# A change to a kernel

A Trainium2 kernel in Tile. Each change is traced through the code before it is run; then its result is given, and at the end why.

## The inputs

From the reference program:

~~~python
D_MODEL = 1024
BATCH = 1
SEQ = 256
DEPTH = 4
N_MIXERS = 3
N_LAYERS_A = (DEPTH + 2) // 3
N_LAYERS_B = (DEPTH + 1) // 3
N_LAYERS_C = DEPTH // 3
HEAD_DIM = 64
ROT_DIM = HEAD_DIM // 4
ROPE_THETA = 500000.0
NORM_EPS = 1e-6
NEG_INF = -1e30
Q_BLOCK = 128
DIFF_HEADS = D_MODEL // (2 * HEAD_DIM)
DIFF_QK_WIDTH = DIFF_HEADS * 2 * HEAD_DIM
DIFF_V_DIM = 2 * HEAD_DIM
DIFF_SUBLN_EPS = 1e-5
MOBA_HEADS = D_MODEL // HEAD_DIM
MOBA_BLOCK = 256
MOBA_TOPK = 3
NSA_HEADS = D_MODEL // HEAD_DIM
NSA_GROUPS = NSA_HEADS // 4
NSA_REP = NSA_HEADS // NSA_GROUPS
NSA_Q_BLOCK = 64
CMP_LEN = 32
CMP_STRIDE = 16
CMP_HIDDEN = 4 * HEAD_DIM
SLC_BLOCK = 64
SLC_TOPK = 16
WINDOW = 512
FORCED_SCORE = 1e9
NSA_KV_WIDTH = NSA_GROUPS * HEAD_DIM
NSA_IN_WIDTH = NSA_HEADS * HEAD_DIM + 6 * NSA_KV_WIDTH + 3 * NSA_HEADS
D_FF = 2816
kernel_name = "hybrid_diff_moba_nsa_macaron_trunk"
_drawn_inputs = setup_inputs
def setup_inputs(seed: int = 0) -> dict:
    key = jax.random.key(seed)
    ks = jax.random.split(key, 15)
    def nrm(k, shape):
        return jax.random.normal(k, shape, jnp.float32)
    def w(k, shape, fan_in):
        return nrm(k, shape) * fan_in ** -0.5
    return {
        "x": nrm(ks[0], (BATCH, SEQ, D_MODEL)),
        "norm_g": 1.0 + 0.05 * nrm(ks[1], (DEPTH, 6, D_MODEL)),
        "ffn_w_in": w(ks[2], (DEPTH, 2, D_MODEL, 2 * D_FF), D_MODEL),
        "ffn_w_out": w(ks[3], (DEPTH, 2, D_FF, D_MODEL), D_FF),
        "diff_w_in": w(ks[4], (N_LAYERS_A, D_MODEL, 3 * DIFF_QK_WIDTH), D_MODEL),
        "diff_w_out": w(ks[5], (N_LAYERS_A, DIFF_HEADS * DIFF_V_DIM, D_MODEL), DIFF_HEADS * DIFF_V_DIM),
        "diff_lambda": 0.1 * nrm(ks[6], (N_LAYERS_A, 4, HEAD_DIM)),
        "diff_subln": 1.0 + 0.05 * nrm(ks[7], (N_LAYERS_A, DIFF_V_DIM)),
        "moba_w_in": w(ks[8], (N_LAYERS_B, D_MODEL, 3 * MOBA_HEADS * HEAD_DIM), D_MODEL),
        "moba_w_out": w(ks[9], (N_LAYERS_B, MOBA_HEADS * HEAD_DIM, D_MODEL), MOBA_HEADS * HEAD_DIM),
        "nsa_w_in": w(ks[10], (N_LAYERS_C, D_MODEL, NSA_IN_WIDTH), D_MODEL),
        "nsa_w_out": w(ks[11], (N_LAYERS_C, NSA_HEADS * HEAD_DIM, D_MODEL), NSA_HEADS * HEAD_DIM),
        "nsa_cmp_pe": 0.2 * nrm(ks[12], (N_LAYERS_C, 2, CMP_LEN, HEAD_DIM)),
        "nsa_cmp_w1": w(ks[13], (N_LAYERS_C, 2, CMP_LEN * HEAD_DIM, CMP_HIDDEN), CMP_LEN * HEAD_DIM),
        "nsa_cmp_w2": w(ks[14], (N_LAYERS_C, 2, CMP_HIDDEN, HEAD_DIM), CMP_HIDDEN),
    }
def setup_inputs(seed=0):
    import zlib
    import numpy as np
    out = dict(_drawn_inputs(seed))
    spreads = {}
    factors = {}
    for name, (base, spread) in spreads.items():
        noise = np.random.default_rng([zlib.crc32(name.encode()), seed]).standard_normal(out[name].shape)
        drawn = base * np.exp(spread * noise) if base else spread * noise
        out[name] = jnp.asarray(drawn.astype(out[name].dtype))
    for name, factor in factors.items():
        out[name] = (out[name] * factor).astype(out[name].dtype)
    return out
~~~

## The kernel

This version passes the check below. Parts that the changes do not touch are left out, as marked.

~~~python
import math
from contextlib import ExitStack
import numpy as np
import concourse.bass as bass
import concourse.tile as tile
from concourse import mybir
F32 = mybir.dt.float32
F32R = mybir.dt.float32r
AF = mybir.ActivationFunctionType
ALU = mybir.AluOpType
AX = mybir.AxisListType
PSUM = bass.MemoryType.PSUM
P = 128
S = 256
NT = S // P
D = 1024
KD = D // P
DEPTH = 4
DH = 64
NPAIR = D // P
D_FF = 2816
ROT = 16
NORM_EPS = 1e-6
SUBLN_EPS = 1e-5
NEG = -1e30
SCALE = DH ** -0.5
NSA_IN = 2608
CMP_LEN = 32
CMP_STRIDE = 16
NC_CMP = S // CMP_STRIDE - 1
CMP_HID = 256
NGRP = 4
IN_NAMES = ["x", "norm_g", "ffn_w_in", "ffn_w_out", "diff_w_in", "diff_w_out", "diff_lambda",
            "diff_subln", "moba_w_in", "moba_w_out", "nsa_w_in", "nsa_w_out", "nsa_cmp_pe",
            "nsa_cmp_w1", "nsa_cmp_w2", "rope"]
class Trunk:
    def __init__(self, tc, ctx, a):
        self.tc, self.nc, self.a = tc, tc.nc, a
        pool = lambda name, bufs, **k: ctx.enter_context(tc.tile_pool(name=name, bufs=bufs, **k))
# ... lines 40 to 46 left out
        self.tp = pool("tp", 2, space=PSUM)
        self.yy = pool("yy", 4, space=PSUM)
# ... lines 49 to 51 left out
    def consts(self):
        nc, c = self.nc, self.const
        self.h = []
        for t in range(NT):
            h = c.tile([P, D], F32, name=f"h{t}")
            nc.sync.dma_start(h, self.a["x"][0, t * P:(t + 1) * P, :])
            self.h.append(h)
        self.ident = c.tile([P, P], F32, name="ident")
# ... lines 60 to 62 left out
        self.negh = c.tile([P, 1], F32, name="negh")
        nc.gpsimd.memset(self.negh, -0.5)
    def attn_consts(self):
        nc, c = self.nc, self.const
        self.mask = c.tile([P, S], F32, name="mask")
# ... lines 68 to 70 left out
        self.cmask = c.tile([P, NT, CMP_STRIDE], F32, name="cmask")
# ... lines 72 to 76 left out
        self.seen = c.tile([P, 1], F32, name="seen")
# ... lines 78 to 80 left out
        self.rope_t = c.tile([P, NT, 2 * ROT], F32, name="rope_t")
        nc.sync.dma_start(self.rope_t, self.a["rope"].rearrange("(t p) c -> p t c", p=P))
    def stat(self, n=1):
        self.n += 1
        return self.small.tile([P, n], F32, tag=f"st{n}", name=f"st{self.n}", bufs=8)
    def power(self, v, n=1):
        r = self.stat(n)
        src = self.negh if n == 1 else self.negh.to_broadcast([P, n])
        self.nc.gpsimd.tensor_tensor(r, v, src, op=ALU.pow)
        return r
    def unit(self, W, r0, nk, c0, w, home=None):
        nc = self.nc
        self.n += 1
        raw = self.raw.tile([P, nk, w], F32, tag="raw", name=f"raw{self.n}")
        nc.sync.dma_start(raw, W[r0:r0 + nk * P, c0:c0 + w].rearrange("(k p) n -> p k n", p=P))
        return self.split_unit(raw, nk, w, home or self.wt)
    def split_unit(self, raw, nk, w, home):
        nc = self.nc
        hi = home.tile([P, nk, w], F32R, tag="hi", name=f"hi{self.n}")
        lo = home.tile([P, nk, w], F32R, tag="lo", name=f"lo{self.n}")
        for k in (slice(0, nk // 2), slice(nk // 2, nk)):
            self.hilo(raw[:, k], hi[:, k], lo[:, k])
        return hi, lo, nk, w
    def product(self, out, x, units, first=True, last=True, cols=None):
        nc = self.nc
        steps = []
        for kt, (hi, lo, nk, w) in units:
            s = slice(0, w) if cols is None else cols
            for k in range(nk):
                steps += [(x[0][:, kt + k, :], hi[:, k, s]), (x[0][:, kt + k, :], lo[:, k, s]),
                          (x[1][:, kt + k, :], hi[:, k, s])]
        for i, (l, r) in enumerate(steps):
            nc.tensor.matmul(out, l, r, start=first and i == 0, stop=last and i == len(steps) - 1)
    def hilo(self, src, hi, lo):
        self.nc.scalar.copy(hi, src)
        self.nc.vector.tensor_tensor(lo, src, hi.bitcast(F32), op=ALU.subtract)
    def bcast_row(self, row, tag):
        self.n += 1
        g = self.work.tile([P, row.shape[-1]], F32, tag=tag, name=f"{tag}{self.n}")
        self.nc.sync.dma_start(g, row[None, :].to_broadcast([P, row.shape[-1]]))
        return g
    def halves(self):
        return [(b, slice(b * 512, b * 512 + 512)) for b in range(2)]
    def scaled(self, t, g):
        self.n += 1
        x = self.work.tile([P, D], F32, tag="xg", name=f"xg{self.n}", bufs=2)
        for _, s in self.halves():
            self.nc.vector.tensor_tensor(x[:, s], self.h[t][:, s], g[:, s], op=ALU.mult)
        return x
    def xturn(self, x, b, X):
        self.n += 1
        tp = self.tp.tile([P, 4, P], F32, tag="tp", name=f"tpx{self.n}")
        for k in range(4):
            self.nc.tensor.transpose(tp[:, k, :], x[:, (4 * b + k) * P:(4 * b + k + 1) * P], self.ident)
        self.hilo(tp, X[0][:, 4 * b:4 * b + 4, :], X[1][:, 4 * b:4 * b + 4, :])
    def xtiles(self):
        self.n += 1
        return [self.xp.tile([P, KD, P], F32R, tag=tag, name=f"{tag}{self.n}") for tag in ("xh", "xl")]
    def rms(self, t):
        return self.power(self.mean_square([self.h[t][:, s] for _, s in self.halves()], 1.0))
    def mean_square(self, parts, f):
        nc = self.nc
        v = None
        for x in parts:
            self.n += 1
            junk = self.work.tile([P, 512], F32, tag="junk", name=f"junk{self.n}")
# ... lines 147 to 155 left out
    def finish(self, t, y, gpost, half, x=None, gg=None):
# ... lines 157 to 160 left out
        X = None
        if x is not None:
            yx = self.work.tile([P, D], F32, tag="yg", name=f"yx{n}")
            X = self.xtiles()
            for b, s in self.halves():
                nc.vector.tensor_tensor(yx[:, s], y[b], gg[:, s], op=ALU.mult)
            for b, s in self.halves():
                nc.vector.scalar_tensor_tensor(x[:, s], yx[:, s], r, x[:, s], op0=ALU.mult, op1=ALU.add)
                self.xturn(x, b, X)
        yg = self.work.tile([P, D], F32, tag="yg", name=f"yg{n}")
        for b, s in self.halves():
            nc.vector.tensor_tensor(yg[:, s], y[b], gpost[:, s], op=ALU.mult)
        for b, s in self.halves():
            nc.vector.scalar_tensor_tensor(self.h[t][:, s], yg[:, s], r, self.h[t][:, s], op0=ALU.mult, op1=ALU.add)
        return X and (X, self.rms(t))
    def out_product(self, t, y, x, units, first, last):
        for _ in self.out_steps(y, x, units, first, last):
            pass
    def out_steps(self, y, x, units, first, last):
        nc = self.nc
        steps = [(kt + k, u, k) for kt, u in units for k in range(u[2])]
        for i, (kt, (hi, lo, _, _), k) in enumerate(steps):
            f, l = first and i == 0, last and i == len(steps) - 1
            for b in range(2):
                s = slice(b * 512, b * 512 + 512)
                nc.tensor.matmul(y[b], x[0][:, kt, :], hi[:, k, s], start=f, stop=False)
                nc.tensor.matmul(y[b], x[0][:, kt, :], lo[:, k, s], start=False, stop=False)
            for b in range(2):
                s = slice(b * 512, b * 512 + 512)
                nc.tensor.matmul(y[b], x[1][:, kt, :], hi[:, k, s], start=False, stop=l)
            yield
    def ybanks(self, t):
        self.n += 1
        return [self.yy.tile([P, 512], F32, tag="yy", name=f"y{self.n}_{t}_{b}") for b in range(2)]
    def ffn(self, l, f, X, ahead, end):
        nc = self.nc
        with self.tc.tile_pool(name=f"ffn{l}{f}", bufs=2, reuse_waits="tile") as pool, \
                self.tc.tile_pool(name=f"wo{l}{f}", bufs=3, reuse_waits="tile") as wo:
            w_in, w_out = self.a["ffn_w_in"][l, f], self.a["ffn_w_out"][l, f]
            chunks = [(c, min(512, D_FF - c)) for c in range(0, D_FF, 512)]
            y = [None, None]
            G = {}
            def in_units(c0, w):
                if w == 512:
                    return [(0, self.unit(w_in, 0, 4, c0, w)), (4, self.unit(w_in, 512, 4, c0, w))]
                return [(0, self.unit(w_in, 0, 8, c0, w))]
            def gate_up(j):
# ... lines 208 to 212 left out
                for which, t in order:
                    ps = self.mm.tile([P, 512], F32, tag="mm", name=f"ps{l}{f}_{j}_{which}{t}")
                    self.product(ps[:, :w], X[t][0], uu if which else ug)
                    if which == 0:
                        sl[t] = pool.tile([P, 512], F32, tag="sl", name=f"sl{l}{f}_{j}_{t}")
                        nc.scalar.activation(sl[t][:, :w], ps[:, :w], AF.Silu, scale=X[t][1])
                    else:
                        g = pool.tile([P, 512], F32, tag="g", name=f"g{l}{f}_{j}_{t}")
# ... lines 221 to 223 left out
            def turn(j, t):
                n = chunks[j][1] // P
                g = G.pop((j, t))
                tp = self.tp.tile([P, 4, P], F32, tag="tp", name=f"tpg{l}{f}_{j}_{t}")
                for k in range(n):
                    nc.tensor.transpose(tp[:, k, :], g[:, k * P:(k + 1) * P], self.ident)
                gh = pool.tile([P, 4, P], F32R, tag="gh", name=f"gh{l}{f}_{j}_{t}", bufs=3)
                gl = pool.tile([P, 4, P], F32R, tag="gl", name=f"gl{l}{f}_{j}_{t}", bufs=3)
                self.hilo(tp[:, :n], gh[:, :n], gl[:, :n])
                G[j, t] = (gh, gl)
            def out_units(j):
                c0, w = chunks[j]
                return [(k, self.unit(w_out, c0 + k * P, 2, 0, D, wo)) for k in range(0, w // P, 2)]
            def out(j, t, units):
                if y[t] is None:
                    y[t] = self.ybanks(t)
                self.out_product(t, y[t], G.pop((j, t)), units, j == 0, j == len(chunks) - 1)
            last = len(chunks) - 1
            for j in range(len(chunks)):
                gate_up(j)
                if j == last:
                    ahead()
                turn(j, 0)
# ... lines 247 to 249 left out
                turn(j, 1)
                if j == last:
                    u2 = out_units(j)
                    out(j, 0, u2)
                    end(0, y[0])
                if j:
                    out(j - 1, 1, u)
                if j == last:
                    out(j, 1, u2)
                    end(1, y[1])
    def attention(self, l, _, X, ahead, end):
        kind, j = l % 3, l // 3
        with self.tc.tile_pool(name=f"attn{l}", bufs=2, reuse_waits="tile") as pool:
            self.pool = pool
            self.qT = pool.tile([P, NPAIR, S], F32, name=f"qT{l}", bufs=1)
            self.kT = pool.tile([P, NPAIR, 2, S], F32, name=f"kT{l}", bufs=1)
            self.nc.gpsimd.memset(self.kT, 0.0)
            self.oT = []
            for t in range(NT):
                oh = pool.tile([P, KD, P], F32R, name=f"oh{l}_{t}", bufs=1)
                ol = pool.tile([P, KD, P], F32R, name=f"ol{l}_{t}", bufs=1)
                self.oT.append((oh, ol))
            w_out = self.a[("diff_w_out", "moba_w_out", "nsa_w_out")[kind]][j]
            units = {}
            y = [None, None]
            def load(k):
                units[k] = (k, self.unit(w_out, k * P, 2, 0, D))
            def out(t, ks, first, last):
                if y[t] is None:
                    pool, tag = ((self.mm, "mm"), (self.yy, "yy"))[t]
                    self.n += 1
                    y[t] = [pool.tile([P, 512], F32, tag=tag, name=f"y{self.n}_{t}_{b}") for b in range(2)]
                return self.out_steps(y[t], self.oT[t], [units[k] for k in ks], first, last)
            def early():
                load(0)
                load(2)
                yield
                for i, _ in enumerate(out(0, (0, 2), True, False)):
                    while i < 3 and ("o", i + 1) not in self.done:
                        yield
                    yield
            self.done = set()
            main, side, quota = getattr(self, ("diff", "moba", "nsa")[kind])(l, j, X, early)
            self.main = main
            for s, _ in enumerate(side):
                for _ in range(quota(s)):
                    next(main, None)
# ... lines 297 to 301 left out
            if kind == 0:
                self.drain(out(1, (0, 2), True, False))
                self.subln()
            self.drain(out(0, (4, 6), False, True))
            end(0, y[0])
            self.drain(out(1, (4, 6) if kind == 0 else (0, 2, 4, 6), kind != 0, True))
            end(1, y[1])
    def until(self, *marks):
        while not self.done.issuperset(marks):
            next(self.main)
    def drain(self, g):
        for _ in g:
            pass
    def chunk(self, W, X, c0, w, nk, take):
        units = []
        def load():
            units.extend((k, self.unit(W, k * P, nk, c0, w)) for k in range(0, KD, nk))
        def run(t):
            self.n += 1
            ps = self.mm.tile([P, 512], F32, tag="mm", name=f"pw{self.n}")
            yield from self.steps(ps[:, :w], X[t][0], units)
            self.flush(take(t, ps[:, :w]))
            yield
        return load, run
    def flush(self, later=None):
        if self.later:
            self.later()
        self.later = later
    def steps(self, out, x, units, first=True, last=True):
        nc = self.nc
        todo = [(kt + k, u, k) for kt, u in units for k in range(u[2])]
        for i, (kt, (hi, lo, _, w), k) in enumerate(todo):
            nc.tensor.matmul(out, x[0][:, kt, :], hi[:, k, :], start=first and i == 0, stop=False)
            nc.tensor.matmul(out, x[0][:, kt, :], lo[:, k, :], start=False, stop=False)
            nc.tensor.matmul(out, x[1][:, kt, :], hi[:, k, :], start=False, stop=last and i == len(todo) - 1)
            yield
    def natural(self, ps, r, heads, dup=1):
        self.n += 1
        x = self.pool.tile([P, heads, dup, DH], F32, tag="nat", name=f"nat{self.n}")
        src = ps.rearrange("p (h d) -> p h d", d=DH)
        for i in range(dup):
            self.nc.scalar.activation(x[:, :, i, :], src, AF.Copy, scale=r)
        return x
    def rope(self, x, t):
        g = self.nc.gpsimd
        n, half = x.shape[1], ROT // 2
        self.n += 1
        s = self.pool.tile([P, n, ROT], F32, tag="rot", name=f"rot{self.n}", bufs=1)
        tab = lambda a, b: self.rope_t[:, t, None, a:b].to_broadcast([P, n, b - a])
        g.tensor_tensor(s[:, :, :half], x[:, :, half:ROT], tab(ROT, ROT + half), op=ALU.mult)
        g.tensor_tensor(s[:, :, half:], x[:, :, :half], tab(ROT + half, 2 * ROT), op=ALU.mult)
        g.tensor_tensor(x[:, :, :ROT], x[:, :, :ROT], tab(0, ROT), op=ALU.mult)
        g.tensor_tensor(x[:, :, :ROT], x[:, :, :ROT], s, op=ALU.add)
    def flip(self, x):
        self.n += 1
        tp = self.tp.tile([P, 4, P], F32, tag="tp", name=f"tpf{self.n}")
        for k in range(4):
            self.nc.tensor.transpose(tp[:, k, :], x[:, k * P:(k + 1) * P], self.ident)
        return tp
    def take_q(self, c, X):
        def take(t, ps):
            x = self.natural(ps, X[t][1], 8)
            self.rope(x[:, :, 0, :], t)
            def later():
                tp = self.flip(x.rearrange("p h u d -> p (h u d)"))
                self.nc.scalar.copy(self.qT[:, 4 * c:4 * c + 4, t * P:(t + 1) * P], tp)
                self.done.add(("q", c, t))
            return later
        return take
    def put_k(self, x, i0, t):
        tp = self.flip(x)
        s = slice(t * P, (t + 1) * P)
        self.nc.vector.tensor_copy(self.kT[:DH, i0:i0 + 4, 0, s], tp[:DH])
        self.nc.scalar.copy(self.kT[DH:, i0:i0 + 4, 1, s], tp[DH:])
    def take_k(self, c, X):
        def take(t, ps):
            x = self.natural(ps, X[t][1], 8)
            self.rope(x[:, :, 0, :], t)
            def later():
                self.put_k(x.rearrange("p h u d -> p (h u d)"), 4 * c, t)
                self.done.add(("k", c, t))
            return later
        return take
    def scores(self, i, kt, t):
        nc = self.nc
        nk = P * (t + 1)
        self.n += 1
        ps = self.yy.tile([P, 2, nk], F32, tag="yy", name=f"sc{self.n}")
        nc.tensor.matmul(ps, self.qT[:, i, t * P:(t + 1) * P], self.kT[:, kt, :, :nk], start=True, stop=True)
        e = self.pool.tile([P, 2, nk], F32, tag=f"e{t}", name=f"e{self.n}", bufs=3)
        top, tot = self.stat(2), self.stat(2)
        for c in range(2):
            nc.vector.tensor_tensor_reduce(e[:, c, :], ps[:, c, :], self.mask[:, S - nk:], -SCALE, 3e38,
                                           op0=ALU.add, op1=ALU.min, accum_out=top[:, c:c + 1])
        for c in range(2):
            nc.scalar.activation(e[:, c, :], e[:, c, :], AF.Exp, scale=-1.0, bias=top[:, c:c + 1],
                                 accum_out=tot[:, c:c + 1])
        r = self.stat(2)
        nc.vector.reciprocal(r, tot)
        return e, tot, r
    def turned(self, a0, a1):
        nc = self.nc
        self.n += 1
        tp = self.tp.tile([P, 4, P], F32, tag="tp", name=f"tpp{self.n}")
        for b, x in enumerate((a0, a1[:, :P], a1[:, P:])):
            nc.tensor.transpose(tp[:, b, :], x, self.ident)
        aT = self.pool.tile([P, 3, P], F32, tag="aT", name=f"aT{self.n}", bufs=3)
        (nc.scalar.copy if self.n % 2 else nc.vector.tensor_copy)(aT, tp[:, :3, :])
        return aT
    def pipeline(self, jobs, lag=2):
        held = {}
        for s in range(len(jobs) + lag):
            if s >= lag:
                held[s - lag] = jobs[s - lag][1](held[s - lag])
            yield
            if s < len(jobs):
                held[s] = jobs[s][0]()
            yield
            if s >= lag:
                jobs[s - lag][2](held.pop(s - lag))
            yield
    def mix(self, i, kt, v, marks, vmarks=(), coef=None, first=True, last=True, more=None):
        nc = self.nc
        def begin():
            self.until(*marks)
            e = []
            for t in range(NT):
                p, _, r = self.scores(i, kt, t)
                if coef is not None:
                    nc.vector.tensor_tensor(r, r, coef[t], op=ALU.mult)
                for c in range(2):
                    nc.vector.tensor_scalar(p[:, c, :], p[:, c, :], r[:, c:c + 1], None, op0=ALU.mult)
                e.append(p)
            return e
        def turn(e):
            return [self.turned(e[0][:, c, :], e[1][:, c, :]) for c in range(2)]
        def end(aT):
            self.until(*vmarks)
            if first:
                self.n += 1
                self.o = self.yy.tile([P, S], F32, tag="yy", name=f"o{self.n}")
            o = self.o
            if more:
                more(o)
            for c in range(2):
                nc.tensor.matmul(o, v(0, c), aT[c][:, :2, :], start=first and c == 0, stop=False,
                                 skip_group_check=True)
                nc.tensor.matmul(o[:, P:], v(1, c), aT[c][:, 2, :], start=False, stop=last and c == 1,
                                 skip_group_check=True)
            if last:
                for t in range(NT):
                    oh, ol = self.oT[t]
                    self.hilo(o[:, t * P:(t + 1) * P], oh[:, i, :], ol[:, i, :])
                self.done.add(("o", i))
        return begin, turn, end
    def moba(self, l, j, X, early):
        nc = self.nc
        W = self.a["moba_w_in"][j]
        vz = self.pool.tile([P, NT, NPAIR, 3, DH], F32, name=f"vz{l}", bufs=1)
        nc.gpsimd.memset(vz, 0.0)
        def take_v(c):
            def take(t, ps):
                src = ps.rearrange("p (i e d) -> p i e d", e=2, d=DH)
                nc.scalar.activation(vz[:, t, 4 * c:4 * c + 4, 0:3:2, :], src, AF.Copy, scale=X[t][1])
                self.done.add(("v", c, t))
            return take
        def job(i):
            return self.mix(i, i, lambda kt, c: vz[:, kt, i, c:c + 2, :].rearrange("p u d -> p (u d)"),
                            *self.marks(i))
        return self.three(W, X, take_v, [job(i) for i in range(NPAIR)], early)
    def marks(self, i):
        c = i // 4
        return [(x, c, t) for x in "qk" for t in range(NT)], [("v", c, t) for t in range(NT)]
    def three(self, W, X, take_v, jobs, early):
        qkv = [[self.chunk(W, X, c * 512, 512, 4, self.take_q(c, X)),
                self.chunk(W, X, D + c * 512, 512, 4, self.take_k(c, X)),
                self.chunk(W, X, 2 * D + c * 512, 512, 4, take_v(c))] for c in range(2)]
        def main():
            (lq, q), (lk, k), (lv, v) = qkv[1]
            yield from q(0)
            lk()
            yield from q(1)
            yield from k(0)
            lv()
            yield from k(1)
            yield from v(0)
            yield from v(1)
            yield from early()
        (lq, q), (lk, k), (lv, v) = qkv[0]
        lq()
        lk()
        self.drain(q(0))
        self.drain(k(0))
        self.drain(q(1))
        lv()
        self.drain(k(1))
        self.drain(v(0))
        qkv[1][0][0]()
        self.drain(v(1))
        return main(), self.pipeline(jobs), lambda s: 3 + (s + 1) % 2 if s < 13 else 2 if s in (13, 16) else 1 if s < 21 else s % 2
    def diff(self, l, j, X, early):
        nc, pool = self.nc, self.pool
        W = self.a["diff_w_in"][j]
        init = 0.8 - 0.6 * math.exp(-0.3 * l)
        v = pool.tile([P, NT, D], F32, name=f"v{l}", bufs=1)
        lam = pool.tile([P, 2, 2, DH], F32, name=f"lam{l}", bufs=1)
        nc.sync.dma_start(lam, self.a["diff_lambda"][j].rearrange("(a b) d -> a b d", a=2)[None]
                          .to_broadcast([P, 2, 2, DH]))
        prod = pool.tile([P, 2, DH], F32, name=f"prod{l}", bufs=1)
        nc.vector.tensor_tensor(prod, lam[:, :, 0, :], lam[:, :, 1, :], op=ALU.mult)
        ex = self.stat(2)
        nc.vector.tensor_reduce(ex, prod, op=ALU.add, axis=AX.X)
        nc.scalar.activation(ex, ex, AF.Exp)
        nlam = pool.tile([P, 1], F32, name=f"nlam{l}", bufs=1)
        nc.vector.tensor_scalar(nlam, ex[:, 1:2], ex[:, 0:1], -init, op0=ALU.subtract, op1=ALU.add)
        gsub = pool.tile([P, 1], F32, name=f"gsub{l}", bufs=1)
        nc.sync.dma_start(gsub, self.a["diff_subln"][j][:, None])
        gs = pool.tile([P, 1], F32, name=f"gs{l}", bufs=1)
        nc.vector.tensor_scalar(gs, gsub, 1.0 - init, None, op0=ALU.mult)
        ready, r0 = [], {}
        def take_v(c):
            def take(t, ps):
                nc.scalar.activation(v[:, t, c * 512:(c + 1) * 512], ps, AF.Copy, scale=X[t][1])
                self.done.add(("v", c, t))
            return take
        def subln():
            while ready:
                i, on = ready.pop(0)
                tp = self.flip(on.rearrange("p t h d -> p (t h d)"))
                for t in range(NT):
                    oh, ol = self.oT[t]
                    src = tp[:, 2 * t:2 * t + 2, :]
                    nc.scalar.activation(oh[:, i:i + 2, :], src, AF.Copy, scale=gs)
                    nc.vector.scalar_tensor_tensor(ol[:, i:i + 2, :], src, gs, oh[:, i:i + 2, :].bitcast(F32),
                                                   op0=ALU.mult, op1=ALU.subtract)
                self.done.update((("o", i), ("o", i + 1)))
        self.subln = subln
        def job(i):
            marks, vmarks = self.marks(i)
            def begin():
                self.until(*marks)
                if i % 2 == 0:
                    self.n += 1
                    self.r0 = self.small.tile([P, 4], F32, tag="r0", name=f"r0{self.n}")
                r0[i] = self.r0
                a = []
                for t in range(NT):
                    e, tot, r = self.scores(i, i, t)
                    c = 2 * t + i % 2
                    nc.vector.tensor_copy(self.r0[:, c:c + 1], r[:, 0:1])
                    f = self.stat()
                    nc.vector.scalar_tensor_tensor(f, r[:, 1:2], nlam, tot[:, 0:1], op0=ALU.mult, op1=ALU.mult)
                    nc.vector.scalar_tensor_tensor(e[:, 0, :], e[:, 1, :], f, e[:, 0, :],
                                                   op0=ALU.mult, op1=ALU.add)
                    a.append(e[:, 0, :])
                return a
            def turn(a):
                if i % 2:
                    subln()
                return self.turned(*a)
            def end(aT):
                self.until(*vmarks)
                s = i % 2
                if s == 0:
                    self.n += 1
                    self.o = self.yy.tile([P, NT, 2, P], F32, tag="yy", name=f"o{self.n}")
                o, vs = self.o, slice(i * P, (i + 1) * P)
                nc.tensor.matmul(o[:, 0, s, :], aT[:, 0, :], v[:, 0, vs], start=True, stop=True)
                nc.tensor.matmul(o[:, 1, s, :], aT[:, 1, :], v[:, 0, vs], start=True, stop=False)
                nc.tensor.matmul(o[:, 1, s, :], aT[:, 2, :], v[:, 1, vs], start=False, stop=True)
                if s == 0:
                    return
                self.n += 1
                o4 = o.rearrange("p t h d -> p (t h) d")
                ssq, ms = self.stat(4), self.stat(4)
                junk = self.work.tile([P, 512], F32, tag="junk", name=f"junks{self.n}")
                for k in range(4):
                    nc.scalar.activation(junk[:, :P], o4[:, k, :], AF.Square, accum_out=ssq[:, k:k + 1])
                for k in range(2):
                    nc.vector.tensor_tensor(ssq, ssq, r0[i], op=ALU.mult)
                nc.vector.tensor_scalar(ms, ssq, 1.0 / P, SUBLN_EPS, op0=ALU.mult, op1=ALU.add)
                r = self.power(ms, 4)
                nc.vector.tensor_tensor(r, r, r0[i], op=ALU.mult)
                on = pool.tile([P, NT, 2, P], F32, tag="on", name=f"on{self.n}", bufs=1)
                nc.vector.tensor_tensor(on.rearrange("p t h d -> p (t h) d"), o4,
                                        r[:, :, None].to_broadcast([P, 4, P]), op=ALU.mult)
                ready.append((i - 1, on))
            return begin, turn, end
        return self.three(W, X, take_v, [job(i) for i in range(NPAIR)], early)
    def nsa(self, l, j, X, early):
        nc, pool, a = self.nc, self.pool, self.a
        W = a["nsa_w_in"][j]
        kc0, ks0, kw0 = D, D + 512, D + 1024
        nb = CMP_STRIDE
        vz = pool.tile([P, NT, 2, 2 * NGRP + 1, DH], F32, name=f"vz{l}", bufs=1)
        nc.gpsimd.memset(vz, 0.0)
        gates = pool.tile([P, NT, 3, 2 * NPAIR], F32, name=f"gates{l}", bufs=1)
        kc = self.work.tile([P, NGRP, S], F32, tag="xg", name=f"kc{l}", bufs=2)
        vc = self.work.tile([P, NGRP, S], F32, tag="yg", name=f"vc{l}")
        for x in (kc, vc):
            nc.gpsimd.memset(x[DH:, :, S - nb:], 0.0)
        def blocks(dst, x, t):
            tp = self.flip(x.rearrange("p h u d -> p (h u d)"))
            n = P - nb
            nc.vector.tensor_copy(dst[:DH, :, t * P:(t + 1) * P], tp[:DH])
            if t == 0:
                nc.scalar.copy(dst[DH:, :, :n], tp[DH:, :, nb:])
            else:
                nc.scalar.copy(dst[DH:, :, n:n + P], tp[DH:])
        def turning(ps, t):
            x = self.natural(ps, X[t][1], NGRP, 2)
            for u in range(2):
                self.rope(x[:, :, u, :], t)
            return x
        def values(branch, t, ps):
            src = ps.rearrange("p (g d) -> p g d", d=DH)
            nc.scalar.activation(vz[:, t, branch, 1::2, :], src, AF.Copy, scale=X[t][1])
        def take_c(t, ps):
            k = turning(ps[:, :256], t)
            v = self.natural(ps[:, 256:], X[t][1], NGRP, 2)
            def later():
                blocks(kc, k, t)
                blocks(vc, v, t)
            return later
        def take_k(branch, t, ps):
            x = turning(ps, t)
            return lambda: self.put_k(x.rearrange("p h u d -> p (h u d)"), branch * NGRP, t)
        def take_s(t, ps):
            values(0, t, ps[:, 256:])
            return take_k(0, t, ps[:, :256])
        def take_w(t, ps):
            values(1, t, ps[:, :256])
            nr = self.stat()
            nc.vector.tensor_scalar(nr, X[t][1], -1.0, None, op0=ALU.mult)
            gt = gates[:, t].rearrange("p c h -> p h c")
            nc.scalar.activation(gt, ps[:, 256:].rearrange("p (h c) -> p h c", c=3), AF.Exp, scale=nr)
            gt = gates[:, t]
            nc.vector.tensor_scalar(gt, gt, 1.0, None, op0=ALU.add)
            nc.vector.reciprocal(gt, gt)
            if t == 0:
                nc.vector.tensor_scalar(gt[:, 0], gt[:, 0], self.seen, None, op0=ALU.mult)
        lc, pc = self.chunk(W, X, kc0, 512, 4, take_c)
        ls, ps = self.chunk(W, X, ks0, 512, 4, take_s)
        lq, pq = self.chunk(W, X, 0, 512, 4, self.take_q(0, X))
        lk, pk = self.chunk(W, X, kw0, 256, 8, lambda t, p: take_k(1, t, p))
        lw, pw = self.chunk(W, X, kw0 + 256, 304, 4, take_w)
        lr, pr = self.chunk(W, X, 512, 512, 4, self.take_q(1, X))
# ... lines 649 to 672 left out
        def compressed(g0):
            es = []
            for t in range(NT):
                self.n += 1
                ps = self.yy.tile([P, 4, 2, 2 * nb], F32, tag="yy", name=f"pc{self.n}")
                for k in range(4):
                    i = 2 * g0 + k
                    nc.tensor.matmul(ps[:, k], self.qT[:, i, t * P:(t + 1) * P], kcb[:, i // 2],
                                     start=True, stop=True)
                e = pool.tile([P, 8, 2 * nb], F32, tag="ec", name=f"ec{self.n}")
                nc.gpsimd.memset(e, 0.0)
                s = e[:, :, :nb]
                nc.vector.tensor_tensor(s, ps[:, :, :, :nb].rearrange("p a b n -> p (a b) n"),
                                        self.cmask[:, t, None, :].to_broadcast([P, 8, nb]), op=ALU.add)
                top, tot, r = self.stat(8), self.stat(8), self.stat(8)
                nc.vector.tensor_reduce(top, s, op=ALU.max, axis=AX.X)
                nc.vector.tensor_tensor(s, s, top[:, :, None].to_broadcast([P, 8, nb]), op=ALU.subtract)
                nc.scalar.activation(s, s, AF.Exp, scale=SCALE)
                nc.vector.tensor_reduce(tot, s, op=ALU.add, axis=AX.X)
                nc.vector.reciprocal(r, tot)
                nc.vector.tensor_tensor(r, r, gates[:, t, 0, 4 * g0:4 * g0 + 8], op=ALU.mult)
                nc.vector.tensor_tensor(s, s, r[:, :, None].to_broadcast([P, 8, nb]), op=ALU.mult)
                es.append(e)
            return es
        def comp_turn(es):
            pT = self.work.tile([P, 2, S], F32, tag="junk", name=f"pT{self.n}")
            for t, e in enumerate(es):
                self.n += 1
                tp = self.tp.tile([P, 4, P], F32, tag="tp", name=f"tpc{self.n}")
                for g in range(2):
                    nc.tensor.transpose(tp[:, g, :], e[:, 4 * g:4 * g + 4, :].rearrange("p r n -> p (r n)"), self.ident)
                nc.scalar.copy(pT[:, :, t * P:(t + 1) * P], tp[:, :2, :])
            return pT
        def job(i, b):
            g = i // 2
            def v(kt, c):
                return vz[:, kt, b, 2 * g + 1 - c:2 * g + 3 - c, :].rearrange("p u d -> p (u d)")
            def more(o):
                nc.tensor.matmul(o, vcb[:, g, i % 2, :], comp[g // 2][:, g % 2, :], start=False, stop=False,
                                 skip_group_check=True)
            coef = [gates[:, t, 1 + b, 2 * i:2 * i + 2] for t in range(NT)]
            begin, turn, end = self.mix(i, NGRP * b + g, v, [("q", i // 4, t) for t in range(NT)], (), coef,
                                        b == 0, b == 1, more if b == 1 else None)
            half, at = i // 4, (i % 4, b)
            def begin2():
                if at == (0, 0):
                    self.until(*[("q", half, t) for t in range(NT)])
                    comp[half] = compressed(2 * half)
                return begin()
            def turn2(e):
                if at == (0, 1):
                    comp[half] = comp_turn(comp[half])
                return turn(e)
            return begin2, turn2, end
        def main():
            yield from pr(0)
            yield from pr(1)
            self.flush()
            yield
            yield from early()
        jobs = [job(i, b) for i in range(NPAIR) for b in range(2)]
        return main(), self.pipeline(jobs), lambda s: s % 4 != 3 if s < 25 else s >= 30 and s % 5 == 0
    def cmp_blocks(self, l, j, kc, vc):
        nc, a = self.nc, self.a
        nb = CMP_STRIDE
        self.n += 1
        raw = self.raw.tile([P, 2048], F32, tag="raw", name=f"room{self.n}")
# ... lines 740 to 751 left out
        tp = self.tp.tile([P, 4, P], F32, tag="tp", name=f"tppe{l}")
        for c in range(2):
            nc.tensor.transpose(tp[:, c, :nb], pe[:, c].rearrange("l u d -> l (u d)"), self.ident[:nb, :nb])
        nc.vector.tensor_copy(peT, tp[:, :2, :nb])
        for c, x in enumerate((kc, vc)):
            x = x.rearrange("p g (n l) -> p (g n) l", l=nb)
            nc.vector.tensor_tensor(x, x, peT[:, c, None, :].to_broadcast([P, NGRP * nb, nb]), op=ALU.add)
            x = x.rearrange("p m l -> p l m")
            m = slice(c * DH, (c + 1) * DH)
            for u, (xh, xl) in enumerate(self.oT):
                self.hilo(x[:, 8 * u:8 * u + 8, :], xh[:, :, m], xl[:, :, m])
        return room
    def cmp_load(self, j, c, room):
        nc = self.nc
        W1 = self.a["nsa_cmp_w1"][j, c].rearrange("(u l d) f -> u d l f", u=2, d=DH)
        units = []
        for k in range(0, CMP_STRIDE, 8):
            self.n += 1
            raw = self.raw.tile([P, 8, CMP_HID], F32, tag="raw", name=f"raw{self.n}")
            for u in range(2):
                nc.sync.dma_start(raw[u * DH:(u + 1) * DH], W1[u, :, k:k + 8, :])
            units.append(self.split_unit(raw, 8, CMP_HID, self.wt))
        room["w1", c] = units
    def cmp_hidden(self, c, room):
        nc = self.nc
        self.n += 1
        ps = self.mm.tile([P, 512], F32, tag="mm", name=f"psh{self.n}")
        for u in range(2):
            self.drain(self.steps(ps[:, :CMP_HID], self.oT[u], [(0, room["w1", c][u])], u == 0, u == 1))
        self.flush()
        s = slice(c * DH, (c + 1) * DH)
        hid, e = room["hid"][s], room["e"][s]
        nc.scalar.activation(e, ps[s, :CMP_HID], AF.Exp, scale=-1.0)
        nc.vector.tensor_scalar(e, e, 1.0, None, op0=ALU.add)
        nc.vector.reciprocal(e, e)
        nc.vector.tensor_tensor(hid, ps[s, :CMP_HID], e, op=ALU.mult)
    def cmp_turn(self, l, room):
        nc, nb = self.nc, CMP_STRIDE
        hid, hk = room["hid"], room["hk"]
        tp = self.tp.tile([P, 4, P], F32, tag="tp", name=f"tph{l}")
        hv = self.work.tile([P, 2, NGRP, 4, 2 * nb], F32, tag="xg", name=f"hv{l}", bufs=2)
        nc.gpsimd.memset(hv, 0.0)
        for k in range(2):
            nc.tensor.transpose(tp[:, k, :], hid[:, k * P:(k + 1) * P], self.ident)
        nc.scalar.copy(hk, tp[:, :2, :DH])
        for k in range(2):
            for r in range(4):
                nc.vector.tensor_copy(hv[:, k, :, r, :nb], tp[:, k, DH:].rearrange("p (g n) -> p g n", n=nb))
        room["hv"] = hv
    def cmp_out(self, l, room):
        nc, nb = self.nc, CMP_STRIDE
        w2, hk, hv = room["w2"], room["hk"], room["hv"]
        kcb = self.pool.tile([P, NGRP, 2, 2 * nb], F32, name=f"kcb{l}", bufs=1)
        vcb = self.work.tile([P, NGRP, 2, P], F32, tag="yg", name=f"vcb{l}")
        nc.gpsimd.memset(kcb, 0.0)
        nc.gpsimd.memset(vcb, 0.0)
        ps = self.yy.tile([P, NGRP, nb], F32, tag="yy", name=f"pk{l}")
        for k in range(2):
            nc.tensor.matmul(ps, w2[:, 0, k].rearrange("p u d -> p (u d)"), hk[:, k, :], start=k == 0, stop=k == 1)
        nc.vector.tensor_copy(kcb[:DH, :, 0, :nb], ps[:DH])
        nc.vector.tensor_copy(kcb[DH:, :, 1, :nb], ps[DH:])
        ps = self.yy.tile([P, NGRP, P], F32, tag="yy", name=f"pv{l}")
        for g in range(NGRP):
            for k in range(2):
                nc.tensor.matmul(ps[:, g, :], hv[:, k, g].rearrange("p r n -> p (r n)"),
                                 w2[:, 1, k].rearrange("p u d -> p (u d)"), start=k == 0, stop=k == 1)
        for r in range(4):
            p, d = slice(32 * r, 32 * r + 32), slice(r % 2 * DH, r % 2 * DH + DH)
            nc.vector.tensor_copy(vcb[p, :, r // 2, d], ps[p, :, d])
        return kcb, vcb
    def run(self, phases):
        a = self.a
        def pre(i):
            l, kind, f = phases[i]
            return self.bcast_row(a["norm_g"][l, {("ffn", 0): 0, ("attn", 0): 2, ("ffn", 1): 4}[kind, f]], "gpre")
        g = pre(0)
        X = [None, None]
# ... lines 829 to 833 left out
        for i, (l, kind, f) in enumerate(phases):
# ... lines 835 to 839 left out
            def ahead():
                nonlocal gg
                if not last:
                    gg = pre(i + 1)
                    for t in range(NT):
                        xs[t] = self.scaled(t, gg)
                    self.nc.vector.tensor_tensor(gg, gg, gpost, op=ALU.mult)
            def end(t, y):
                after[t] = self.finish(t, y, gpost, kind == "ffn", xs[t], gg)
                if last:
                    self.nc.sync.dma_start(a["out"][0, t * P:(t + 1) * P, :], self.h[t])
            (self.ffn if kind == "ffn" else self.attention)(l, f, list(X), ahead, end)
            X = after
PHASES = [(l, k, f) for l in range(DEPTH) for k, f in (("ffn", 0), ("attn", 0), ("ffn", 1))]
def rope_table():
    half = ROT // 2
    inv = np.float32(500000.0) ** (-np.arange(half, dtype=np.float32) / np.float32(half))
    ang = np.arange(S, dtype=np.float32)[:, None] * inv[None, :]
    c, s = np.cos(ang), np.sin(ang)
    return np.concatenate([c, c, -s, s], axis=1).astype(np.float32)
def program(tc, args, phases=PHASES):
    with ExitStack() as ctx:
        tr = Trunk(tc, ctx, args)
        if any(k == "attn" for _, k, _ in phases):
            tr.attn_consts()
        tr.run(phases)
def kernel(**inputs):
# ... lines 867 to 870 left out
    for name in IN_NAMES:
        v = rope_table() if name == "rope" else np.ascontiguousarray(inputs[name])
        arrays[f"in_{name}"] = v
        args[name] = nc.dram_tensor(f"in_{name}", v.shape, mybir.dt.from_np(v.dtype), kind="ExternalInput").ap()
    args["out"] = nc.dram_tensor("out", (1, S, D), F32, kind="ExternalOutput").ap()
# ... lines 876 to 880 left out
~~~

## The check

Each version is built for the chip and then run in the instruction-level simulator with its race detector on. The run must end, and the outputs must be finite and agree with the reference within bounds. A version can fail by a data race, a semaphore race, a deadlock, NaN or inf, wrong values, a read of memory that it has not written, or a refusal by the build. The simulator fills memory that was never written with NaN and refuses most reads of bytes that still belong to an earlier tile. Tile gives a tile its slot at its first write; tiles of one tag take their slots in the order in which the code first writes them, while other ready work may be reordered; a deadlock over slots is found when the kernel is built.

## Change 1, to the kernel above

~~~diff
--- before.py
+++ after.py
@@ -262,8 +262,7 @@
         with self.tc.tile_pool(name=f"attn{l}", bufs=2, reuse_waits="tile") as pool:
             self.pool = pool
             self.qT = pool.tile([P, NPAIR, S], F32, name=f"qT{l}", bufs=1)
-            self.kT = pool.tile([P, NPAIR, 2, S], F32, name=f"kT{l}", bufs=1)
-            self.nc.gpsimd.memset(self.kT, 0.0)
+            self.kT = pool.tile([P, NPAIR, S], F32, name=f"kT{l}", bufs=1)
             self.oT = []
             for t in range(NT):
                 oh = pool.tile([P, KD, P], F32R, name=f"oh{l}_{t}", bufs=1)
@@ -371,8 +370,7 @@
     def put_k(self, x, i0, t):
         tp = self.flip(x)
         s = slice(t * P, (t + 1) * P)
-        self.nc.vector.tensor_copy(self.kT[:DH, i0:i0 + 4, 0, s], tp[:DH])
-        self.nc.scalar.copy(self.kT[DH:, i0:i0 + 4, 1, s], tp[DH:])
+        self.nc.vector.tensor_copy(self.kT[:, i0:i0 + 4, s], tp)
     def take_k(self, c, X):
         def take(t, ps):
             x = self.natural(ps, X[t][1], 8)
@@ -387,7 +385,9 @@
         nk = P * (t + 1)
         self.n += 1
         ps = self.yy.tile([P, 2, nk], F32, tag="yy", name=f"sc{self.n}")
-        nc.tensor.matmul(ps, self.qT[:, i, t * P:(t + 1) * P], self.kT[:, kt, :, :nk], start=True, stop=True)
+        for c in range(2):
+            d = slice(c * DH, (c + 1) * DH)
+            nc.tensor.matmul(ps[:, c, :], self.qT[d, i, t * P:(t + 1) * P], self.kT[d, kt, :nk], start=True, stop=True)
         e = self.pool.tile([P, 2, nk], F32, tag=f"e{t}", name=f"e{self.n}", bufs=3)
         top, tot = self.stat(2), self.stat(2)
         for c in range(2):
@@ -444,9 +444,10 @@
             if more:
                 more(o)
             for c in range(2):
-                nc.tensor.matmul(o, v(0, c), aT[c][:, :2, :], start=first and c == 0, stop=False,
+                nc.tensor.matmul(o[c * DH:(c + 1) * DH, :], v(0, c), aT[c][:, :2, :], start=first, stop=False,
                                  skip_group_check=True)
-                nc.tensor.matmul(o[:, P:], v(1, c), aT[c][:, 2, :], start=False, stop=last and c == 1,
+            for c in range(2):
+                nc.tensor.matmul(o[c * DH:(c + 1) * DH, P:], v(1, c), aT[c][:, 2, :], start=False, stop=last,
                                  skip_group_check=True)
             if last:
                 for t in range(NT):
@@ -457,17 +458,14 @@
     def moba(self, l, j, X, early):
         nc = self.nc
         W = self.a["moba_w_in"][j]
-        vz = self.pool.tile([P, NT, NPAIR, 3, DH], F32, name=f"vz{l}", bufs=1)
-        nc.gpsimd.memset(vz, 0.0)
+        v = self.pool.tile([P, NT, D], F32, name=f"v{l}", bufs=1)
         def take_v(c):
             def take(t, ps):
-                src = ps.rearrange("p (i e d) -> p i e d", e=2, d=DH)
-                nc.scalar.activation(vz[:, t, 4 * c:4 * c + 4, 0:3:2, :], src, AF.Copy, scale=X[t][1])
+                nc.scalar.activation(v[:, t, c * 512:(c + 1) * 512], ps, AF.Copy, scale=X[t][1])
                 self.done.add(("v", c, t))
             return take
         def job(i):
-            return self.mix(i, i, lambda kt, c: vz[:, kt, i, c:c + 2, :].rearrange("p u d -> p (u d)"),
-                            *self.marks(i))
+            return self.mix(i, i, lambda kt, c: v[:, kt, (2 * i + c) * DH:(2 * i + c + 1) * DH], *self.marks(i))
         return self.three(W, X, take_v, [job(i) for i in range(NPAIR)], early)
     def marks(self, i):
         c = i // 4
@@ -593,8 +591,7 @@
         W = a["nsa_w_in"][j]
         kc0, ks0, kw0 = D, D + 512, D + 1024
         nb = CMP_STRIDE
-        vz = pool.tile([P, NT, 2, 2 * NGRP + 1, DH], F32, name=f"vz{l}", bufs=1)
-        nc.gpsimd.memset(vz, 0.0)
+        vz = pool.tile([P, NT, 2, NGRP, DH], F32, name=f"vz{l}", bufs=1)
         gates = pool.tile([P, NT, 3, 2 * NPAIR], F32, name=f"gates{l}", bufs=1)
         kc = self.work.tile([P, NGRP, S], F32, tag="xg", name=f"kc{l}", bufs=2)
         vc = self.work.tile([P, NGRP, S], F32, tag="yg", name=f"vc{l}")
@@ -615,7 +612,7 @@
             return x
         def values(branch, t, ps):
             src = ps.rearrange("p (g d) -> p g d", d=DH)
-            nc.scalar.activation(vz[:, t, branch, 1::2, :], src, AF.Copy, scale=X[t][1])
+            nc.scalar.activation(vz[:, t, branch, :, :], src, AF.Copy, scale=X[t][1])
         def take_c(t, ps):
             k = turning(ps[:, :256], t)
             v = self.natural(ps[:, 256:], X[t][1], NGRP, 2)
@@ -706,7 +703,7 @@
         def job(i, b):
             g = i // 2
             def v(kt, c):
-                return vz[:, kt, b, 2 * g + 1 - c:2 * g + 3 - c, :].rearrange("p u d -> p (u d)")
+                return vz[:, kt, b, g, :]
             def more(o):
                 nc.tensor.matmul(o, vcb[:, g, i % 2, :], comp[g // 2][:, g % 2, :], start=False, stop=False,
                                  skip_group_check=True)
~~~

### Trace

1. The hunks, in order.
 - `attention`: `kT` shrinks from [P, 8, 2, 256] to [P, 8, 256], and its memset goes.
 - `put_k`: one VectorE copy of all 128 partitions replaces a VectorE and a ScalarE half copy.
 - `scores`: one K=128 matmul into `ps` (tag "yy", one bank) becomes two K=64 matmuls, on partitions 0-63 and 64-127.
 - `mix`: `o` is written in partition halves by M=64 matmuls, with `start=first` for both halves, and the loop is split in two.
 - `moba`: zero-padded `vz` becomes `v` [P, 2, 1024], its memset goes, and `take_v` and the lambda change.
 - `nsa`: `vz` becomes [P, 2, 2, 4, 64], its memset goes, and `values` and `v(kt, c)` change.

2. `kT` coverage. Are all bytes written before they are read, now that the memset is gone? For diff and moba, `take_k(c)` calls `put_k(x, 4 * c, t)` with c, t in {0, 1}: pair indices 0-3 and 4-7, columns 0-127 and 128-255. That is the whole tensor. `scores(i, kt, 0)` reads `:128` and `scores(i, kt, 1)` reads `:256`. `begin` runs `self.until(*marks)`, with "q" and "k" marks for both t, so the tracing order puts the writes first, and Tile orders the instructions from the recorded accesses. No unwritten byte is read.

3. `put_k` shapes. `tp` from `flip` is [P, 4, 128] and the destination `self.kT[:, i0:i0 + 4, s]` is [P, 4, 128]. VectorE may read fp32 PSUM, and there is only one PSUM input. Head 2i sits on partitions 0-63 and head 2i+1 on 64-127, as in `qT`. In nsa, `natural(..., NGRP, 2)` duplicates each group, so chunk k holds group k in both halves. `put_k(..., branch * NGRP, t)` fills indices 0-3 or 4-7, and `mix` reads `NGRP * b + g`. The values agree.

4. `scores` arithmetic. For c=0, d=0:64, the stationary operand is `qT[0:64, i, 128t:128t+128]` ([64, 128]) and the moving one `kT[0:64, kt, :nk]` ([64, nk]). The output is `ps[:, 0, :]`: 128 partitions, nk columns. For c=1 both operands start at partition 64. Dropping the zero half leaves each sum unchanged. At t=1, nk=256, so `ps` is 2*256*4 = 2048 B, exactly one bank: c=0 in bytes 0-1023, c=1 in bytes 1024-2047. At t=0, nk=128: bytes 0-511 and 512-1023 of one bank.

5. `scores` accumulation bits. Does the second `start=True` spoil the first result? It clears has_written over the bank and the four quadrants but leaves data alone, and nothing accumulates on c=0 afterwards. Values survive in that respect.

6. `scores` concurrency. Which array rows do the two matmuls use? The row tile follows the operands' start partition: c=0 takes rows 0-63, c=1 rows 64-127. Both use all 128 columns and write partitions 0-127 of the same bank. The two are issued back to back: the loop holds only the two `nc.tensor.matmul` calls. The Trainium skill, on tiling in the TensorE page, states that matmuls on distinct row groups run concurrently, starting about 4 ns apart. For nk=256 each streams for over 100 ns, so the two streams overlap almost wholly.

7. Does anything hold the second until the first is done? Both are on the TensorE queue, and Tile gives two TensorE instructions of one tensor queue order only. No other engine stands between them, as VectorE's `tensor_tensor_reduce` comes after both. The PSUM page of the Trainium skill says that different row tiles may not access one bank at the same time, and that two TensorE writes from different row tiles of one tiling mode into one bank and quadrant raise the collision error at 4 or more fp32 columns. Disjoint columns do not help, since the rule is by bank and quadrant. In-order start and end do not separate the streams either. Here there are 128 or 256 columns over all four quadrants: a bank conflict.

8. When is it first met? Phase 1 is layer 0 attention, kind 0, `diff`, whose `job(0)` `begin` calls `self.scores(0, 0, 0)`. The removed single matmul was K=128 and used one full-height tile, so the hazard is new. All later calls repeat it, in moba and nsa too.

9. `mix` under the same test. The c=0 matmul writes `o[0:64, :]` and c=1 writes `o[64:128, :]`, from `v(0, c)` [128, 64] and `aT[c][:, :2, :]` [128, 256]. K is 128 in both, so these are column tiles at 0 and 64 sharing all rows. Different column tiles may access one bank on disjoint partitions. `start=True` for c=1 clears quadrants 2-3 only, so c=0's bits stay. The next pair, on `o[.., P:]` with `start=False`, adds onto set bits in its own quadrants. This hunk holds.

10. In nsa, b=0 has first=True and last=False, and starts both halves. At b=1, `more(o)` writes all 128 partitions with `start=False`, adding where every bit is set, then the halves add. Between b=0 and b=1 of one i the tile is the same `self.o`. Sums are complete.

11. moba `v`: `take_v(c)` writes columns 512c to 512c+511 for each t, and the lambda reads `(2 * i + c) * DH`; for i=7, c=1 that is 960:1024, in bounds. `until(*vmarks)` precedes the read. nsa `values`: `src` is [P, 4, 64], as is `vz[:, t, branch, :, :]`; g runs 0-3. All regions are written by `take_s` and `take_w`; the driver calls of `pc`, `ps`, `pw` lie in left-out lines, so their order is not judged. Space only shrinks.

12. Weighing: addressing, coverage, bits and shapes all hold. The fault is the pair of K=64 matmuls in `scores` from row tiles 0 and 64 into one PSUM bank with only queue order between them, present at every call from layer 0 on. The remaining doubt is whether the simulator's detector models concurrency of row tiles. The forecast is a PSUM bank conflict reported as a race.

Verdict before the run: it fails with a data race (chance of passing: 23 in 100).

### Result

The version failed with a data race.

~~~text
PsumBankConflict: PSUM bank conflict (core 0): PE WRITE(sc129_1883) and the earlier PE WRITE(sc129_1883) both use PSUM bank 4, partitions 0-31, and nothing orders them: the earlier instruction is PE instruction #1089 and engine PE is only synchronized with PE instructions through #1048. PSUM collision: two Tensor Engine matmuls from different row tiles (stationary operands at SBUF partitions 0 and 64, tiling mode 64x128) write the same PSUM bank quadrant (partitions 0-127 and 0-127) without ordering. The PE array runs different row tiles of one tiling mode concurrently; on trn2 this is NRT error 1004 (PSUM_COLLISION) at 4 or more fp32 columns per matmul and silently wrong sums at 1-2 columns.
Prior Instruction I-1884 :  PE Matmult out=[dt.float32@sc129_1883_set:[[256, 128], [1, 128]]] in=[dt.float32@kT0_1582_set:[[2048, 64], [1, 128]], dt.float32@qT0_1581_set:[[2048, 64], [1, 128]]] start_tensor_calc=True stop_tensor_calc=True tile_size=(64, 128) tile_position=(0, 0) 
Current Instruction I-1885 :  PE Matmult out=[dt.float32@sc129_1883_set+128:[[256, 128], [1, 128]]] in=[dt.float32@kT0_1582_set+131072:[[2048, 64], [1, 128]], dt.float32@qT0_1581_set+131072:[[2048, 64], [1, 128]]] start_tensor_calc=True stop_tensor_calc=True tile_size=(64, 128) tile_position=(64, 0)  update:S[PE_49]+=14
~~~

## Trying a fix

Steps 6 to 8 found it: in `scores`, I-1884 at tile_position (0, 0) and I-1885 at (64, 0) both write sc129_1883, bank 4. Each row tile needs its own bank; two "yy" tiles supply that and keep the K=64 products unpadded.

~~~diff
--- before.py
+++ after.py
@@ -385,12 +385,12 @@
         nk = P * (t + 1)
         self.n += 1
-        ps = self.yy.tile([P, 2, nk], F32, tag="yy", name=f"sc{self.n}")
+        ps = [self.yy.tile([P, nk], F32, tag="yy", name=f"sc{self.n}_{c}") for c in range(2)]
         for c in range(2):
             d = slice(c * DH, (c + 1) * DH)
-            nc.tensor.matmul(ps[:, c, :], self.qT[d, i, t * P:(t + 1) * P], self.kT[d, kt, :nk], start=True, stop=True)
+            nc.tensor.matmul(ps[c], self.qT[d, i, t * P:(t + 1) * P], self.kT[d, kt, :nk], start=True, stop=True)
         e = self.pool.tile([P, 2, nk], F32, tag=f"e{t}", name=f"e{self.n}", bufs=3)
         top, tot = self.stat(2), self.stat(2)
         for c in range(2):
-            nc.vector.tensor_tensor_reduce(e[:, c, :], ps[:, c, :], self.mask[:, S - nk:], -SCALE, 3e38,
+            nc.vector.tensor_tensor_reduce(e[:, c, :], ps[c], self.mask[:, S - nk:], -SCALE, 3e38,
                                            op0=ALU.add, op1=ALU.min, accum_out=top[:, c:c + 1])
         for c in range(2):
~~~

Two live PSUM tiles never share a bank, so the paired matmuls no longer meet. The tag "yy" keeps its four slots and the PSUM total is unchanged: one open `o` leaves three, a score pair needs two, and the reductions free them without waiting for `o`. Reuse of a slot waits for its last reader. The remaining risk is a second fault in the column halves of `mix` or in left-out nsa lines; it weighs little. Chance of passing: 86 in 100.

The patched version passed the check.

The run confirms the cure for the simulator; on a chip the patched version was not run. Each row tile now writes its own bank, no order is added between the two matmuls, and the K=64 split stays whole. The price is that a `scores` call takes two of the four "yy" slots instead of one, so fewer calls can be in flight. A wait between the two matmuls into one tile would also separate them, but would give up their overlap.

## Why change 1 failed

The deciding rule is that different row tiles of one tiling mode may not write one bank quadrant at the same time. It comes from the Trainium skill's PSUM page and is repeated in the message. The passing kernel ran one K=128 matmul over zero-padded `kT`, so there was a single row tile. A chip would be harmed: that page measured error 1004 at 4 or more fp32 columns. This kernel on a chip: not run.

The trace in hindsight. The forecast was right. Steps 6 and 7 decided it, and step 8 placed it at the first call, `self.scores(0, 0, 0)`. The message agrees: a tile row of 256 elements and 128 columns per write, so t=0. The result settles step 12's doubt, since the detector does model concurrent row tiles. Step 9's column tiles in `mix`, and the new `kT`, `v` and `vz` layouts, remain in the patched version, so the simulator accepts them together; no run tested one alone. Step 11 left the order of the nsa driver calls unjudged because those lines are not printed; the passing run met no unwritten read there.

To carry over. When matmuls take their operands from different row tiles, as when a zero-padded K=128 matmul is split into K=64 matmuls on partitions 0-63 and 64-127, check that they do not write one PSUM bank quadrant at the same time. Give each row tile its own bank, or make the second matmul wait until the first is complete; disjoint columns and TensorE queue order do not separate them. Splitting the output partitions instead gives column tiles, which may share a bank on disjoint partitions.
